# A change to a kernel

A Trainium2 kernel in raw Bass. Each change is traced through the code before it is run; then its result is given, and at the end why.

## The inputs

From the reference program:

~~~python
D_MODEL = 1024
BATCH = 1
SEQ = 256
DEPTH = 4
N_MIXERS = 3
N_GDN = (DEPTH + 2) // 3
N_SB = (DEPTH + 1) // 3
N_DSA = DEPTH // 3
D_FF = 2816
NORM_EPS = 1e-6
ROPE_THETA = 500000.0
Q_BLOCK = 128
GDN_HEADS = 8
GDN_HEAD_DIM = 128
GDN_DIM = GDN_HEADS * GDN_HEAD_DIM
GDN_CONV = 4
GDN_CHUNK = 64
GDN_IN = 4 * GDN_DIM + 2 * GDN_HEADS
SB_HEADS = 8
SB_HEAD_DIM = 128
SB_DIM = SB_HEADS * SB_HEAD_DIM
DSA_HEADS = 8
DSA_Q_RANK = 384
DSA_KV_RANK = 256
DSA_ROPE_DIM = 32
DSA_NOPE_DIM = 96
DSA_QK_DIM = DSA_ROPE_DIM + DSA_NOPE_DIM
DSA_V_DIM = 128
DSA_IDX_HEADS = 8
DSA_IDX_DIM = 64
DSA_TOPK_MAX = 256
DSA_IN = DSA_Q_RANK + DSA_KV_RANK + DSA_ROPE_DIM + DSA_IDX_DIM + DSA_IDX_HEADS
DEPTH_2 = 2
GRID_W = 64
CTX_LEN = 256
N_SUB = 3
NA_HEADS = 8
NA_HEAD_DIM = 64
NA_KH = 8
NA_KW = 16
ML_HEADS = 4
ML_HEAD_DIM = 128
ML_CHUNK = 128
ROPE_THETA_2 = 10000.0
SG_CHUNK = 128
SG_WIDTH = 2048
SG_GROUPS = 8
NA_WIDTH = NA_HEADS * NA_HEAD_DIM
ML_WIDTH = ML_HEADS * ML_HEAD_DIM
def setup_inputs(seed=0):
    out = dict(first_inputs(seed))
    for name, value in second_inputs(seed + 1).items():
        if name != "x":
            out[name + "_2"] = value
    return out
def setup_inputs(seed=0):
    import zlib
    import numpy as np
    out = dict(_drawn_inputs(seed))
    spreads = {}
    factors = {'dsa_cq_norm': 3.309,
     'dsa_ckv_norm': 8.0,
     'dsa_kidx_norm': 3.391,
     'na_rpb_2': 47.613,
     'ml_head_g_2': 8.0,
     'sg_ln_g_2': 8.0,
     'sg_ln_b_2': 40.959,
     'sg_b_s_2': 3.888}
    for name, (base, spread) in spreads.items():
        noise = np.random.default_rng([zlib.crc32(name.encode()), seed]).standard_normal(out[name].shape)
        drawn = base * np.exp(spread * noise) if base else spread * noise
        out[name] = jnp.asarray(drawn.astype(out[name].dtype))
    for name, factor in factors.items():
        out[name] = (out[name] * factor).astype(out[name].dtype)
    return out
~~~

## The kernel

This version passes the check below. Parts that the changes do not touch are left out, as marked.

~~~python
import math
import concourse.bass as bass
from concourse import mybir
from contextlib import ExitStack
FP32 = mybir.dt.float32
FP32R = mybir.dt.float32r
ALU = mybir.AluOpType
ACT = mybir.ActivationFunctionType
AX = mybir.AxisListType
P = 128
D = 1024
KD = D // P
T = 256
TT = T // P
FF = 2816
EPS = 1e-6
CH = 256
NCH = FF // CH
NFT = FF // P
RING = 3
# ... lines 21 to 26 left out
UPB = 3
PB = 512
PLAN = [("ffn", 0), ("gdn", 0), ("ffn", 1), ("ffn", 2), ("sb", 0), ("ffn", 3), ("ffn", 4), ("dsa", 0),
# ... lines 30 to 37 stand in the diff
    out, loads, mixer_loads, norms, ffns, updates, units, splits = [], 0, 0, 0, 0, 0, 0, 0
    for kind, n in PLAN:
        layer = sum(k in ("gdn", "sb", "dsa") for k, _ in PLAN[:len(out)])
        out.append(dict(kind=kind, n=n, load=loads, mixer_load=mixer_loads, norm=norms, layer=layer, ffn=ffns,
                        update=updates, unit=units, split=splits))
# ... lines 43 to 58 left out
ARENA = 19456
ROWS_DMAS = 16 * 6
C_IDENT = 0
C_NHALF = 128
C_ONES = 192
C_UPPER = 320
# ... lines 65 to 75 left out
NCONST = C_SBNEG + P
# ... lines 77 to 115 left out
def build(nc, A, out):
    ctx = ExitStack()
    def sb(name, shape):
        return ctx.enter_context(nc.sbuf_tensor(name, shape, FP32))
    def sem(name):
# ... lines 121 to 128 stand in the diff
    PARTS = TT * D + ARENA + UPB * T
    both = parts("parts", [P, PARTS])
# ... lines 131 to 133 left out
        def take(self, *shape):
            n = math.prod(shape)
            ap = both[:, self.at:self.at + n]
            self.at += n
            return ap.rearrange("p (a b) -> p a b", b=shape[1])
    pieces = Pieces()
    h_hi = pieces.take(KD, T)
    pieces.at = PARTS - 2 * GU_SLOTS * GU - 2 * UPB * D - 2 * UPB * T - KD * T
# ... lines 142 to 145 left out
    H_LO = pieces.at - TT * D
# ... lines 147 to 150 left out
    xn = sb("xn", [P, TT, D])
    ring = sb("ring", [P, RING, SLOT])
    x_sb = sb("x_sb", [P, TT, D])
    silu = sb("silu", [P, UPB, T])
    sumsq = sb("sumsq", [P, 2 * TT])
    rstd = sb("rstd", [P, TT])
    consts = sb("consts", [P, NCONST])
# ... lines 158 to 161 left out
    ps = ctx.enter_context(nc.psum_tensor("ps", [P, 8, PB], FP32))
    ident = consts[:, C_IDENT:C_IDENT + P]
# ... lines 164 to 169 left out
    load_done = [sem(f"load_done{i}") for i in range(RING)]
    load_used = sem("load_used")
# ... lines 172 to 178 left out
    up_done = sem("up_done")
# ... lines 180 to 187 left out
    gu_lower = sem("gu_lower")
# ... lines 189 to 191 left out
    h_split = sem("h_split")
    a_parts = sem("a_parts")
    out_done = sem("out_done")
    dve_step = sem("dve_step")
    act_step = sem("act_step")
    pool_step = sem("pool_step")
    class Steps:
        def __init__(self, sem):
            self.sem, self.count = sem, 0
        def done(self, eng, ins):
            self.count += 1
            ins.then_inc(self.sem, 1)
            eng.wait_ge(self.sem, self.count)
    dve_steps, act_steps, pool_steps = Steps(dve_step), Steps(act_step), Steps(pool_step)
    def wait_loaded(pe, load):
        pe.wait_ge(load_done[load % RING], 48 * (load // RING + 1))
    def wait_slot_free(sp, load):
        before = load - RING
        if before < 0:
            return
        at = [at for at in PLACES if at["load"] <= before and LOADS[at["kind"]]][-1]
        if at["kind"] == "ffn":
            sp.wait_ge(down_lower, NFT * at["ffn"] + 2 * (before - at["load"] + 1))
# ... lines 215 to 221 stand in the diff
                sp.wait_ge(even_ps, EVEN_ENDS[n - 1])
            else:
                sp.wait_ge(sgu_ps, min(6 * n, len(SGU)))
        else:
            before -= OWN_SIGNAL.get(at["kind"], 0)
            sp.wait_ge(load_used, at["mixer_load"] + before - at["load"] + 1)
    def slot(load):
        return ring[:, load % RING, :]
    def part(load, n):
        return ring[:, load % RING, n * PART:(n + 1) * PART]
    QUARTERS = [(t, h, slice(h * PB, (h + 1) * PB)) for t in range(TT) for h in range(2)]
    NQ = len(QUARTERS)
# ... lines 234 to 238 left out
        kind, n = at["kind"], at["n"]
# ... lines 240 to 249 left out
        row_load(sp, [a for a in PLACES if (a["kind"], a["n"]) == ROWED[n]][0])
    def square_act(act, at, q, k=0, src=x_sb):
        n = at["norm"] + k
        t, h, cols = QUARTERS[q]
# ... lines 254 to 269 left out
    def norm_act(act, at, k=0, src=x_sb):
# ... lines 271 to 275 left out
    def norm_pool(pool, at, k=0):
# ... lines 277 to 283 left out
        t, h, cols = QUARTERS[q]
# ... lines 285 to 294 left out
    def scale_rows(dve, at, t, src=x_sb):
# ... lines 296 to 312 left out
    def norm_dve(dve, at, after, src=x_sb):
# ... lines 314 to 324 left out
    def wait_h(pe, at, t):
        pe.wait_ge(hT_ready, h_before(at) + t + 1)
        pe.wait_ge(h_shifted, shifted_before(at) + t + 1)
# ... lines 328 to 330 left out
        t, h, _ = QUARTERS[q]
# ... lines 332 to 334 left out
    def modulate_dve(dve, at, q, scale, shift, k=0, dst=None):
# ... lines 336 to 347 left out
    def quarter_modulate_act(act, at, q, scale, shift, dst=None):
# ... lines 349 to 354 left out
        t, h, _ = QUARTERS[q]
# ... lines 356 to 361 left out
    def norm_copy_act(act, at):
        for q in range(NQ - 1):
            square_act(act, at, q)
        quarter_copy(act, at, 0)
        square_act(act, at, NQ - 1)
        quarter_copy(act, at, 2)
    def norm_copy_dve(dve, at):
        norm_dve(dve, at, lambda t: quarter_copy(dve, at, 2 * t + 1))
# ... lines 370 to 379 left out
    def norm_split_dve(dve, at):
        def lower_rows(t):
            for q in (2 * t, 2 * t + 1):
                h = q % 2
                dve.wait_ge(h_upper, NQ * at["split"] + q + 1)
                part_ = (slice(None), slice(4 * h, 4 * h + 4), slice(t * P, (t + 1) * P))
                nc.vector.tensor_tensor(h_lo[part_], turned_ps(q), h_hi[part_], ALU.subtract).then_inc(h_split, 1)
        norm_dve(dve, at, lower_rows)
    def row_products(dst, h_rows, w_u, w_l, k0=0, last=KD - 1):
        for n in range(w_u.shape[1]):
            k = k0 + n
            h_u, h_l = h_hi[:, k, h_rows], h_lo[:, k, h_rows]
            nc.tensor.matmul(dst, h_u, w_u[:, n, :], start=(k == 0), stop=False)
            nc.tensor.matmul(dst, h_u, w_l[:, n, :], start=False, stop=False)
            ins = nc.tensor.matmul(dst, h_l, w_u[:, n, :], start=False, stop=(k == last))
        return ins
    def column_products(dst, w_u, w_l, cols):
        for k in range(KD):
            nc.tensor.matmul(dst, w_u[:, k, cols], h_hi[:, k, :], start=(k == 0), stop=False)
            nc.tensor.matmul(dst, w_u[:, k, cols], h_lo[:, k, :], start=False, stop=False)
            ins = nc.tensor.matmul(dst, w_l[:, k, cols], h_hi[:, k, :], start=False, stop=(k == KD - 1))
        return ins
    def unit_parts(at, j):
        return (w.rearrange("p (k f) -> p k f", k=KD) for w in gu_buffers(at, j))
    def norm_pe(pe, at, t, k=0):
        n = at["norm"] + k
        for q in (2 * t, 2 * t + 1):
            pe.wait_ge(xn_ready, NQ * n + q + 1)
            for c in range(4):
                col = (4 * (q % 2) + c) * P
                ins = nc.tensor.transpose(ps[:, 4 + q, c * P:(c + 1) * P], xn[:, t, col:col + P], ident)
            ins.then_inc(turned, 1)
    def spin(n, bank=0):
# ... lines 413 to 472 left out
    def ffn_load(sp, at, first, it=None):
# ... lines 474 to 481 left out
        else:
            sp.wait_ge(down_lower, NFT * at["ffn"] + 2 * (first - RING + 1) + it * (2 * RING))
            col, chunk = first * CH + it * (RING * CH), it * RING + first
# ... lines 485 to 512 left out
    def is_ffn(at):
        return at is not None and at["kind"] == "ffn"
    def owner(at, j):
        return (next_step(at), j - UNITS[at["kind"]]) if j >= UNITS[at["kind"]] else (at, j)
# ... lines 517 to 527 stand in the diff
    def sides(ap):
        return ap.rearrange("p (s r) -> p s r", s=2)
# ... lines 530 to 535 left out
        return w[:, 0:GU // D, :].rearrange("p a d -> p (a d)")
    def unit_freed(at, j):
# ... lines 538 to 544 stand in the diff
    def count(n, it, step):
        return n if it is None else n + step * it
    def gu_upper_act(act, at, j, it=None):
        at, j = owner(at, j)
        g = unit_load(at, j)
        if j == 0 or g != unit_load(at, j - 1):
            act.wait_ge(load_done[g % RING], count(48 * (g // RING + 1), it, 48))
        if is_ffn(at) and j == THIRD:
            if at["ffn"]:
                act.wait_ge(down_done, NFT * at["ffn"])
# ... lines 555 to 557 left out
    def down_upper_act(act, at, j, it=None):
# ... lines 559 to 564 left out
    def gu_lower_dve(dve, at, j, it=None, sides_=slice(0, 2)):
        at, j = owner(at, j)
        upper, lower = (sides(w)[:, sides_, :] for w in gu_buffers(at, j))
        dve.wait_ge(gu_upper, count(at["unit"] + j + 1, it, 2 * RING))
        ins = nc.vector.tensor_tensor(lower, unit_raw(at, j)[:, sides_, :], upper, ALU.subtract)
        if sides_.stop == 2:
            ins.then_inc(gu_lower, 1)
    def down_lower_dve(dve, at, j, it=None):
# ... lines 573 to 576 left out
    def table(name):
        nc.scalar.preload_act_table_set(name)
# ... lines 579 to 621 left out
        def turn(b, it=None):
            pe.wait_ge(a_parts, count(f0 + 2 * b + 2, it, 2 * RING))
            for c in range(2):
                for t in range(TT):
                    ins = nc.tensor.transpose(ps[:, TURN_BANK, c * T + t * P:c * T + (t + 1) * P],
                                              silu[:, t, c * P:(c + 1) * P], ident)
            ins.then_inc(a_turned, 1)
# ... lines 629 to 666 left out
        elif last_step(at) in MIXERS and at["n"] < 8:
# ... lines 668 to 739 left out
        for q, (t, h, _) in enumerate(QUARTERS):
# ... lines 741 to 759 left out
        def silu_of(b, t, it):
            act.wait_ge(up_done, count(sums_done(at, b, t), it, 4 * RING))
            nc.scalar.activation(silu[:, t, :], ps[:, UP_BANK + t, 0:T], ACT.Silu).then_inc(silu_done, 1)
# ... lines 763 to 793 left out
        layer, j, cond, _ = GATES["ffn", at["n"]]
# ... lines 795 to 797 left out
        if not (last_step(at) in MIXERS or at is PLACES[0]):
# ... lines 799 to 859 left out
        done = [(tail_done, (NQ - 1) * at["ffn"] + q + 1) for q in range(NQ - 1)] + [(down_done, f0 + NFT)]
# ... lines 861 to 872 left out
    def add_to_x(dve, at, done, dst, factor, row=None, signal=None):
        for q, (t, h, cols) in enumerate(QUARTERS):
# ... lines 875 to 885 left out
    GH = 8
    mix_out_done = sem("mix_out_done")
    mix_in_ready = sem("mix_in_ready")
    class Carve:
        def __init__(self):
            self.at = 0
        def take(self, *shape):
            n = 1
            for s in shape:
# ... lines 895 to 901 stand in the diff
                ap = ap.rearrange("p (a b c) -> p a b c", b=shape[1], c=shape[2])
            return ap
    MIXERS = [a for a in PLACES if a["kind"] in ("gdn", "sb", "dsa", "even", "sgu")]
# ... lines 905 to 907 left out
    def w_out_sp(sp, at, first, w, tiles=KD, per_load=4):
# ... lines 909 to 915 left out
    def w_out_pe(pe, at, first, lhs, tiles=KD, per_load=4):
        if lhs is hT:
            pe.wait_ge(mix_in_ready, mix_in_before(at) + MIX_IN[at["kind"]])
        def matmul(k, q):
            t, h, _ = QUARTERS[q]
            g = at["load"] + first + k // per_load
            col = (k % per_load) * D + h * PB
            return nc.tensor.matmul(ps[:, q, :], lhs[:, k, t * P:(t + 1) * P], slot(g)[:, col:col + PB],
                                    start=(k == 0), stop=(k == tiles - 1), skip_group_check=True)
# ... lines 925 to 931 left out
        wait_loaded(pe, at["load"] + first + tiles // per_load - 1)
# ... lines 933 to 939 left out
        before = (NQ - 1) * MIXERS.index(at)
        return [(mix_out_done, before + q + 1) for q in range(NQ - 1)] + [end]
    def bc_last(ap, n):
        return ap[:, :, None].to_broadcast([P, ap.shape[1], n])
    def bc_mid(ap, n):
        return ap[:, None, :].to_broadcast([P, n, ap.shape[1]])
    def col(name, n=P):
        return consts[:, name:name + n]
    NQKV, LEVELS = 24, 7
# ... lines 949 to 965 stand in the diff
    g_g = g_small[:, 16:32]
    g_beta = g_small[:, 32:48]
    g_gc = g_small[:, 48:64]
# ... lines 969 to 971 left out
    g_t1 = g_small[:, 96:112]
    g_t2 = g_small[:, 112:128]
    g_ss = g_small[:, 128:160]
    g_oss = g_small[:, 160:176]
    g_A = g_small[:, 176:184]
# ... lines 977 to 989 stand in the diff
    gdn_ss = sem("gdn_ss")
    gdn_rs = sem("gdn_rs")
    gdn_n = sem("gdn_n")
    gdn_Tps = sem("gdn_Tps")
    gdn_T = sem("gdn_T")
    gdn_kd = sem("gdn_kd")
    gdn_prep = sem("gdn_prep")
    gdn_D = sem("gdn_D")
# ... lines 998 to 1021 left out
    def at_level(j, t, lv, hg):
        return len(SCHED) * HG * j + SCHED.index((t, lv)) * HG + hg + 1
# ... lines 1024 to 1047 stand in the diff
        j = at["n"]
        norm_pe(pe, at, 0)
        mod_rest_pe(pe, at)
        def turn(c):
            pe.wait_ge(gdn_silu, NQKV * j + c + 1)
            if NQKV * j + c >= 3:
                pe.wait_ge(gdn_tok, NQKV * j + c - 2)
            for t in range(TT):
# ... lines 1056 to 1128 stand in the diff
                h, cs = 4 * hg + h4, slice(h4 * P, (h4 + 1) * P)
# ... lines 1130 to 1151 stand in the diff
        def four(hg):
            return [(4 * hg + h4, slice(h4 * P, (h4 + 1) * P)) for h4 in range(4)]
# ... lines 1154 to 1206 left out
        for hg in range(HG):
# ... lines 1208 to 1212 left out
        for hg in range(HG):
# ... lines 1214 to 1218 left out
        for hg in range(HG):
# ... lines 1220 to 1222 left out
        for hg in range(HG):
# ... lines 1224 to 1228 left out
        for hg in range(HG):
# ... lines 1230 to 1232 left out
        for hg in range(HG):
# ... lines 1234 to 1243 left out
        def out_matmul(k, q):
            t, h, _ = QUARTERS[q]
# ... lines 1246 to 1263 left out
        for q in (2, 3):
            for k in range(4, KD):
                ins = out_matmul(k, q)
            ins.then_inc(mix_out_done if q == 2 else load_used, 1)
    def heads_to_hT_pe(pe, src, ready, before, turned_sem):
        for t in range(TT):
            pe.wait_ge(ready, before + t + 1)
            for h in range(2):
                for c in range(4):
                    ins = nc.tensor.transpose(ps[:, 4 + 2 * t + h, c * P:(c + 1) * P],
                                              src[:, t, (4 * h + c) * P:(4 * h + c + 1) * P], ident)
                ins.then_inc(turned_sem, 1)
    def gdn_act(act, at):
# ... lines 1277 to 1285 stand in the diff
                                 scale=g_cw[:, j, 3 * NQKV + c:3 * NQKV + c + 1]).then_inc(gdn_tap, 1)
        def silu_of(c):
            act.wait_ge(gdn_conv, NQKV * j + c + 1)
            if NQKV * j + c >= 3:
                act.wait_ge(gdn_flip, NQKV * j + c - 2)
            nc.scalar.activation(silu[:, c % 3, :], aT[:, c % 3, :], ACT.Silu).then_inc(gdn_silu, 1)
        def to_tok(c):
            act.wait_ge(gdn_flip, NQKV * j + c + 1)
# ... lines 1294 to 1342 stand in the diff
                act.wait_ge(gdn_Wps, at_level(j, t, lv, hg))
                if last >= 0:
# ... lines 1345 to 1347 left out
        def copy_u(t):
            for hg in range(HG):
                act.wait_ge(gdn_ups, 4 * j + 2 * t + hg + 1)
                nc.scalar.activation(g_tok[:, t, 2 * D + hg * GW:2 * D + (hg + 1) * GW],
                                     ps[:, (6 if t == 0 else 4) + hg, :], ACT.Copy).then_inc(gdn_u, 1)
# ... lines 1353 to 1356 left out
        for hg in range(HG):
            act.wait_ge(gdn_Sps, 2 * j + hg + 1)
            nc.scalar.activation(g_S[:, 4 * hg:4 * hg + 4, :], ps[:, 6 + hg, :].rearrange("p (h c) -> p h c", c=P),
                                 ACT.Copy).then_inc(gdn_S, 1)
        copy_u(1)
        for q, (t, h, _) in enumerate(QUARTERS):
            act.wait_ge(gdn_oT, 4 * j + q + 1)
            nc.scalar.activation(hT[:, 4 * h:4 * h + 4, t * P:(t + 1) * P], turned_ps(q), ACT.Copy,
                                 scale=g_ng[:, j:j + 1]).then_inc(mix_in_ready, 1)
# ... lines 1366 to 1374 stand in the diff
            for back in (1, 2, 3):
                ins = nc.vector.scalar_tensor_tensor(out=acc[:, back:T], in0=x_c[:, 0:T - back],
                                                     scalar=w[3 - back], in1=acc[:, back:T],
                                                     op0=ALU.mult, op1=ALU.add)
                if back < 3:
                    step(dve, ins)
# ... lines 1381 to 1391 stand in the diff
            nc.vector.tensor_tensor(qk, qk, bc_last(g_ss[:, 16 * t:16 * t + 16], P), ALU.mult).then_inc(gdn_n, 1)
        def values(t):
            v = g_tok[:, t, 2 * D:3 * D].rearrange("p (h d) -> p h d", d=P)
            step(dve, nc.vector.tensor_tensor(v, v, bc_last(g_beta[:, 8 * t:8 * t + 8], P), ALU.mult))
# ... lines 1396 to 1402 stand in the diff
                                              ALU.add))
            nc.vector.tensor_tensor(wide(g_V[:, g, :]), wide(g_V[:, g, :]), bc_mid(col(C_CNEG), 4), ALU.subtract)\
                .then_inc(gdn_D, 1)
        def lower(g):
            t, hg = GROUPS[g]
            nc.vector.tensor_tensor(g_L[:, g, :], g_V[:, g, :], ps[:, 4 * t + hg, :], ALU.mult).then_inc(gdn_L, 1)
# ... lines 1409 to 1423 stand in the diff
                g = HG * t + hg
                Ti, V = g_Ti[:, g, :], g_V[:, g, :]
# ... lines 1426 to 1430 left out
                else:
                    dve.wait_ge(gdn_TV, at_merge(j, t, lv, hg))
                    if lv < LEVELS - 1:
# ... lines 1434 to 1462 stand in the diff
        differences(2)
        dve.wait_ge(gdn_Tps, 8 * j + 4)
# ... lines 1465 to 1473 stand in the diff
        group(3)
        for t, lv in SCHED[1:-1]:
            update(t, lv)
        for hg in range(HG):
            dve.wait_ge(gdn_ops, 4 * j + hg + 1)
            nc.vector.tensor_copy(xn[:, 0, hg * GW:(hg + 1) * GW], ps[:, 2 + hg, :]).then_inc(gdn_o, 1)
# ... lines 1480 to 1494 left out
        for hg in range(HG):
# ... lines 1496 to 1503 left out
        for hg in range(HG):
# ... lines 1505 to 1536 left out
    car = Carve()
    car.take(TT * D + T, 1)
    s_t, s_lb, s_lf, s_att = (car.take(3, SC) for _ in range(4))
    car.at = H_LO - TT * D - 16 * T
# ... lines 1541 to 1599 left out
        def values(h):
            att, bank = s_att[:, h % 3, :], ps[:, 4 + h % 2, :]
            pe.wait_ge(sb_e, h + 1)
            pe.wait_ge(sb_vs, 4)
            if h >= 2:
                pe.wait_ge(mix_in_ready, mix_in_before(at) + h - 1)
            v = [s_v[:, t, h * P:(h + 1) * P] for t in range(TT)]
            nc.tensor.matmul(bank[:, 0:T], v[0], att[:, 0:T], start=True, stop=False)
            nc.tensor.matmul(bank[:, P:T], v[1], att[:, T:SC], start=False, stop=True).then_inc(sb_o, 1)
# ... lines 1609 to 1680 left out
    car = Carve()
# ... lines 1682 to 1695 left out
    car = Carve()
# ... lines 1697 to 1975 left out
        def step(ins):
            dve_steps.done(dve, ins)
# ... lines 1978 to 2031 left out
        for t, cols in ((0, slice(0, P)), (1, slice(P, SC))):
# ... lines 2033 to 2063 left out
        def step(ins):
            pool_steps.done(pool, ins)
# ... lines 2066 to 2085 left out
    MC = 2 * P
# ... lines 2087 to 2108 left out
    GATES = {("ffn", 8): (0, 0, 1, 0.5), ("ffn", 9): (0, 0, 0, 0.5), ("even", 0): (0, 1, 0, 1.0),
# ... lines 2110 to 2118 left out
        layer, j, cond, _ = GATES[at["kind"], at["n"]]
# ... lines 2120 to 2137 left out
        def load_a(first, it=None):
            col = (6 * f + 2 * first) * P if it is None else it * MC + (6 * f + 2 * first) * P
            pool.dma_start(m_w[0], w[0][:, :, bass.ds(col, MC)]).then_inc(m_loaded[0], 32)
        def load_b(first, it=None):
# ... lines 2142 to 2166 left out
        for n, (chunk, cond, at_u) in enumerate(M_PIECES):
# ... lines 2168 to 2188 left out
        for n, (chunk, cond, at_u) in enumerate(M_PIECES):
# ... lines 2190 to 2242 left out
    car = Carve()
# ... lines 2244 to 2323 left out
        w_out_pe(pe, at, 6, sg_u, tiles=SGT)
# ... lines 2325 to 2342 left out
    def squares(t):
        return xn[:, :, :].rearrange("p t d -> p (t d)")
    def sgu_dve(dve, at):
        step = dve_steps.done
# ... lines 2347 to 2378 left out
    NH, NDH, GRID = 8, 64, 64
    MH, MW = 4, P
    MX = MW + 1
    car = Carve()
# ... lines 2383 to 2396 left out
    car = Carve()
# ... lines 2398 to 2652 left out
        units = 2 * NH
        def unit(u):
            h, t = divmod(u, 2)
            return h, t, slice((h % 2) * NDH, (h % 2 + 1) * NDH)
# ... lines 2657 to 2719 left out
        for n, (q, _, _, _, dst, func, factor) in enumerate(EVEN):
# ... lines 2721 to 2747 left out
        units = 2 * NH
# ... lines 2749 to 2769 left out
        step = dve_steps.done
# ... lines 2771 to 2789 left out
        step(dve, nc.vector.scalar_tensor_tensor(out=e_gl, in0=e_ga, scalar=0.0, in1=e_gl,
                                                 op0=ALU.min, op1=ALU.subtract))
# ... lines 2792 to 2910 left out
        units = 2 * NH
# ... lines 2912 to 3002 left out
~~~

## The check

Each version is built for the chip and then run in the instruction-level simulator with its race detector on. The run must end, and the outputs must be finite and agree with the reference within bounds. A version can fail by a data race, a semaphore race, a deadlock, NaN or inf, wrong values, a read of memory that it has not written, or a refusal by the build. The simulator fills memory that was never written with NaN and refuses most reads of bytes that still belong to an earlier tile.

## Change 1, to the kernel above

~~~diff
--- before.py
+++ after.py
@@ -30,8 +30,8 @@
         ("ffn", 5), ("ffn", 6), ("gdn", 1), ("ffn", 7), ("ffn", 8), ("final", 0), ("ffn", 9), ("even", 0),
         ("ffn", 10), ("ffn", 11), ("sgu", 0), ("ffn", 12), ("final", 1)]
 LOADS = {"ffn": NCH, "gdn": 8, "sb": 6, "dsa": 5, "even": 7, "sgu": 10, "final": 0}
-OWN_SIGNAL = {"gdn": 4, "sb": 4, "even": 5, "sgu": 6}
-UNITS = {"ffn": NFT, "sb": 12}
+OWN_SIGNAL = {"gdn": 6, "sb": 4, "even": 5, "sgu": 6}
+UNITS = {"ffn": NFT, "gdn": 16, "sb": 12}
 CTX_FFN = 8
 NORMS = {"ffn": 1, "gdn": 1, "sb": 1, "dsa": 1, "even": 2, "sgu": 1, "final": 0}
 def places():
@@ -121,8 +121,8 @@
         return ctx.enter_context(nc.semaphore(name))
     with ExitStack() as shared:
         hT = shared.enter_context(nc.sbuf_tensor("hT", [P, KD, T], FP32))
-        arena = shared.enter_context(nc.sbuf_tensor("arena", [P, ARENA], FP32))
-        aT = shared.enter_context(nc.sbuf_tensor("aT", [P, UPB, T], FP32))
+        arena = shared.enter_context(nc.sbuf_tensor("arena", [P, ARENA + UPB * T], FP32))
+    aT = arena[:, ARENA:ARENA + UPB * T].rearrange("p (a b) -> p a b", b=T)
     def parts(name, shape):
         return ctx.enter_context(nc.sbuf_tensor(name, shape, FP32R))
     GU = 2 * KD * P
@@ -215,7 +215,7 @@
         elif before - at["load"] < OWN_SIGNAL.get(at["kind"], 0):
             n = before - at["load"] + 1
             if at["kind"] == "gdn":
-                sp.wait_ge(gdn_qkv, NQKV * at["n"] + 6 * n)
+                sp.wait_ge(gu_lower, at["unit"] + GDN_FREED[n - 1])
             elif at["kind"] == "sb":
                 sp.wait_ge(gu_lower, at["unit"] + 3 * n)
             elif at["kind"] == "even":
@@ -517,11 +517,15 @@
     def has_units(at):
         return at is not None and at["kind"] in UNITS
     def unit_load(at, j):
+        if at["kind"] == "gdn":
+            return at["load"] + (j + 1) // 3
         return at["load"] + j // (2 if is_ffn(at) else 3)
     def unit_raw(at, j):
         g = unit_load(at, j)
         if is_ffn(at):
             return sides(ring[:, g % RING, 0:2 * PART])[:, :, (j % 2) * HALF_PART:(j % 2 + 1) * HALF_PART]
+        if at["kind"] == "gdn":
+            return sides(part(g, j if j < 2 else (j - 2) % 3))
         return sides(part(g, j % 3))
     def down_raw(g, j):
         return ring[:, g % RING, 2 * PART + (j % 2) * D:2 * PART + (j % 2 + 1) * D]
@@ -538,7 +542,7 @@
         if j < 0:
             at = [a for a in PLACES[:PLACES.index(at)] if a["kind"] in UNITS][-1]
             j += UNITS[at["kind"]]
-        first = is_ffn(at) and j < 2
+        first = at["kind"] in ("ffn", "gdn") and j < 2
         return 2 * at["unit"] + (3 + j if first else 2 * j + 2)
     def sums_done(at, b, t):
         return 2 * at["unit"] + (2 + 2 * t if b == 0 else 4 * b + 3 + t)
@@ -895,7 +899,7 @@
                 n *= s
             ap = arena[:, self.at:self.at + n]
             self.at += n
-            assert self.at <= ARENA
+            assert self.at <= ARENA + UPB * T
             if len(shape) == 2:
                 ap = ap.rearrange("p (a b) -> p a b", b=shape[1])
             if len(shape) == 3:
@@ -949,17 +953,22 @@
     HG = 2
     GW = 4 * P
     car = Carve()
+    g_z = car.take(TT, D)
+    g_wu, g_wl = (both[:, 2 * TT * D + n * KD * 16:2 * TT * D + (n + 1) * KD * 16].rearrange("p (k c) -> p k c", c=16)
+                  for n in range(2))
+    car.take(T, 1)
+    g_T = car.take(16, T)
+    g_V, g_QK = (car.take(TT * HG, GW) for _ in range(2))
     g_tok = car.take(TT, 3 * D)
-    g_T = car.take(16, T)
-    g_z = car.take(TT, D)
+    assert car.at == H_LO
+    g_S = car.take(GH, P)
     g_W, g_C0 = (car.take(HG, GW) for _ in range(2))
-    g_V, g_QK = (car.take(TT * HG, GW) for _ in range(2))
-    g_S = car.take(GH, P)
     gate_row = sb("gate_row", [P, D])
     g_C = [g_C0[:, 0, :], g_C0[:, 1, :], gate_row[:, 0:GW], gate_row[:, GW:2 * GW]]
     g_L = hT[:, :, :].rearrange("p k t -> p (k t)").rearrange("p (g c) -> p g c", c=GW)
     g_Ti = xn[:, :, :].rearrange("p t d -> p (t d)").rearrange("p (g c) -> p g c", c=GW)
-    g_sq = g_T[:, 0:8, :].rearrange("p c t -> p (c t)")
+    g_sq = xn[:, :, :].rearrange("p t d -> p (t d)")
+    g_gT = silu[0:16, 2, :]
     g_osq = g_W[:, :, :].rearrange("p g c -> p (g c)")
     g_small = sb("g_small", [P, 256])
     g_in = g_small[:, 0:16]
@@ -977,13 +986,14 @@
     g_rows = sb("g_rows", [P, 2, 16])
     g_cw = cols_T[:, :, 0:96]
     g_ng = cols_T[:, 0, 96:98]
-    gdn_qkv = sem("gdn_qkv")
+    gdn_gw = sem("gdn_gw")
+    gdn_gT = sem("gdn_gT")
+    gdn_sq = sem("gdn_sq")
     gdn_tap = sem("gdn_tap")
     gdn_conv = sem("gdn_conv")
     gdn_silu = sem("gdn_silu")
     gdn_flip = sem("gdn_flip")
     gdn_tok = sem("gdn_tok")
-    gdn_zps = sem("gdn_zps")
     gdn_z = sem("gdn_z")
     gdn_gps = sem("gdn_gps")
     gdn_gates = sem("gdn_gates")
@@ -1024,24 +1034,33 @@
     MERGES = [(t, lv) for t, lv in SCHED if lv]
     def at_merge(j, t, lv, hg):
         return len(MERGES) * HG * j + MERGES.index((t, lv)) * HG + hg + 1
+    GDN_UNITS = [("z", 0), ("z", 1)] + [("c", n) for n in range(9)] + [("z", 2), ("c", 9), ("z", 3), ("c", 10), ("c", 11)]
+    GDN_FREED = [3, 5, 8, 11, 14, 16]
+    def chunk_done(at, c):
+        return 2 * at["unit"] + 2 * GDN_UNITS.index(("c", c // 2)) + c % 2 + 1
+    def z_done(at, q, t):
+        if q < 2:
+            return 2 * at["unit"] + 2 * t + q + 1
+        return 2 * at["unit"] + 2 * GDN_UNITS.index(("z", q)) + t + 1
+    def z_bank(q, t):
+        return ((0, 2), (3, 7))[q // 2][t]
+    def gate_raw(at):
+        return part(at["load"], 2)[:, 0:KD * 16].rearrange("p (k c) -> p k c", c=16)
     def gdn_sp_(sp, at):
         w = A["gdn_w_in"][at["n"]].rearrange("(k p) c -> p k c", p=P)
         def cols(g, n, c, width=CH):
             return sp.dma_start(part(g, n)[:, 0:KD * width].rearrange("p (k c) -> p k c", k=KD),
                                 w[:, :, c:c + width])
-        for n in range(4):
+        for n in range(6):
             g = at["load"] + n
             wait_slot_free(sp, g)
-            for m in range(3):
-                cols(g, m, (3 * n + m) * CH).then_inc(load_done[g % RING], 16)
-        g = at["load"] + 4
-        wait_slot_free(sp, g)
-        for m in range(3):
-            cols(g, m, 3 * D + m * CH).then_inc(load_done[g % RING], 16)
-        g = at["load"] + 5
-        wait_slot_free(sp, g)
-        cols(g, 0, 3 * D + 3 * CH).then_inc(load_done[g % RING], 16)
-        cols(g, 1, 4 * D, 16).then_inc(load_done[g % RING], 32)
+            units = [u for u in range(len(GDN_UNITS)) if unit_load(at, u) == g]
+            for m, u in enumerate(units):
+                kind, q = GDN_UNITS[u]
+                cols(g, m, q * CH + (3 * D if kind == "z" else 0))\
+                    .then_inc(load_done[g % RING], 32 if n == 5 and m == 1 else 16)
+            if n == 0:
+                cols(g, 2, 4 * D, 16).then_inc(load_done[g % RING], 16)
         w_out_sp(sp, at, 6, A["gdn_w_out"][at["n"]])
         next_row_sp(sp, at)
     def gdn_pe(pe, at):
@@ -1056,73 +1075,87 @@
                 ins = nc.tensor.transpose(ps[:, 4 + c % 3, t * P:(t + 1) * P],
                                           silu[:, c % 3, t * P:(t + 1) * P], ident)
             ins.then_inc(gdn_flip, 1)
-        def qkv(c, a, b):
-            w = part(at["load"] + c // 6, c % 6 // 2).rearrange("p (k c) -> p k c", k=KD)
-            for k in range(KD):
-                ins = nc.tensor.matmul(ps[:, c % 3, a:b], w[:, k, (c % 2) * P:(c % 2 + 1) * P], hT[:, k, a:b],
-                                       start=(k == 0), stop=(k == KD - 1))
-            return ins
-        for c in range(NQKV):
-            if c % 6 == 0:
-                wait_loaded(pe, at["load"] + c // 6)
+        def chunk(u, c):
             if NQKV * j + c >= 3:
                 pe.wait_ge(gdn_conv, NQKV * j + c - 2)
-            if c == 0:
-                wait_h(pe, at, 0)
-                qkv(0, 0, P)
-                qkv(1, 0, P)
-                norm_pe(pe, at, 1)
-                wait_h(pe, at, 1)
-            qkv(c, P if c < 2 else 0, T).then_inc(gdn_qkv, 1)
-            if c >= 2:
-                turn(c - 2)
+            if c in (0, 2):
+                pe.wait_ge(gdn_z, 4 * j + 1 + c // 2)
+            column_products(ps[:, c % 3, 0:T], *unit_parts(at, u), slice((c % 2) * P, (c % 2 + 1) * P))\
+                .then_inc(up_done, 1)
+        def z(u, q, t):
+            row_products(ps[:, z_bank(q, t), (q % 2) * CH:(q % 2 + 1) * CH], slice(t * P, (t + 1) * P),
+                         *unit_parts(at, u)).then_inc(up_done, 1)
+        def gates():
+            pe.wait_ge(gdn_gw, 2 * j + 2)
+            column_products(ps[0:16, 6, 0:T], g_wu, g_wl, slice(0, 16)).then_inc(gdn_gps, 1)
+        def gates_turned():
+            pe.wait_ge(gdn_gT, j + 1)
+            for t in range(TT):
+                ins = nc.tensor.transpose(ps[:, 7, t * 16:(t + 1) * 16], g_gT[:, t * P:(t + 1) * P],
+                                          consts[0:16, C_IDENT:C_IDENT + 16])
+            ins.then_inc(gdn_gps, 1)
+        def gates_summed():
+            pe.wait_ge(gdn_gates, 6 * j + 3)
+            for t in range(TT):
+                nc.tensor.matmul(ps[:, 7, 64 + 8 * t:72 + 8 * t], col(C_UPPER), g_g[:, 8 * t:8 * t + 8],
+                                 start=True, stop=True)
+            nc.tensor.matmul(ps[:, 7, 80:88], col(C_ONES), g_g[:, 0:8], start=True, stop=True).then_inc(gdn_gates, 1)
+        for t in range(TT):
+            pe.wait_ge(h_split, NQ * at["split"] + 2 * t + 2)
+            for q in range(2):
+                if t == 0:
+                    pe.wait_ge(gu_lower, at["unit"] + q + 1)
+                z(q, q, t)
+                if t == 0 and q == 0:
+                    norm_pe(pe, at, 1)
+        gates()
+        for u in range(2, len(GDN_UNITS)):
+            kind, n = GDN_UNITS[u]
+            pe.wait_ge(gu_lower, at["unit"] + u + 1)
+            if kind == "z":
+                if n == 2:
+                    pe.wait_ge(gdn_gates, 6 * j + 5)
+                for t in range(TT):
+                    z(u, n, t)
+                continue
+            for c in (2 * n, 2 * n + 1):
+                chunk(u, c)
+                if c == 0:
+                    gates_turned()
+                if c == 5:
+                    gates_summed()
+                if c >= 2:
+                    turn(c - 2)
         turn(NQKV - 2)
-        turn(NQKV - 1)
-        pe.wait_ge(gdn_conv, NQKV * (j + 1))
-        pe.wait_ge(gdn_tok, NQKV * (j + 1))
-        wait_loaded(pe, at["load"] + 4)
-        wait_loaded(pe, at["load"] + 5)
-        w = part(at["load"] + 5, 1)[:, 0:16 * KD].rearrange("p (k c) -> p k c", k=KD)
-        for t in range(TT):
-            for k in range(KD):
-                ins = nc.tensor.matmul(ps[:, 7, t * 16:(t + 1) * 16], hT[:, k, t * P:(t + 1) * P], w[:, k, :],
-                                       start=(k == 0), stop=(k == KD - 1))
-        ins.then_inc(gdn_gps, 1)
-        def z(q):
-            w = part(at["load"] + 4 + q // 3, q % 3).rearrange("p (k c) -> p k c", k=KD)
-            for t in range(TT):
-                for k in range(KD):
-                    ins = nc.tensor.matmul(ps[:, 2 * t + q // 2, (q % 2) * CH:(q % 2 + 1) * CH],
-                                           hT[:, k, t * P:(t + 1) * P], w[:, k, :],
-                                           start=(k == 0), stop=(k == KD - 1))
-                if q % 2:
-                    ins.then_inc(gdn_zps, 1)
-            if q == 2:
-                ins.then_inc(load_used, 1)
-        def to_rows(t):
+        def to_rows(n):
+            t, q = divmod(n, 4)
             pe.wait_ge(gdn_n, TT * j + t + 1)
-            for q in range(4):
-                n = 4 * t + q
-                if n >= 2:
-                    pe.wait_ge(gdn_T, 8 * j + n - 1)
-                for c in range(4):
-                    ins = nc.tensor.transpose(ps[:, 4 + n % 2, c * P:(c + 1) * P],
-                                              g_tok[:, t, (4 * q + c) * P:(4 * q + c + 1) * P], ident)
-                ins.then_inc(gdn_Tps, 1)
+            if n < 2:
+                pe.wait_ge(gdn_tok, NQKV * j + NQKV - 2 + n)
+            else:
+                pe.wait_ge(gdn_T, 8 * j + n - 1)
+            for c in range(4):
+                ins = nc.tensor.transpose(ps[:, 4 + n % 2, c * P:(c + 1) * P],
+                                          g_tok[:, t, (4 * q + c) * P:(4 * q + c + 1) * P], ident)
+            ins.then_inc(gdn_Tps, 1)
         def spread(g):
             t, hg = GROUPS[g]
-            if g:
-                pe.wait_ge(gdn_D, 4 * j + g)
+            if g == 0:
+                pe.wait_ge(gdn_z, 4 * j + 4)
+            elif g == 1:
+                pe.wait_ge(gdn_tok, NQKV * (j + 1))
+            else:
+                pe.wait_ge(gdn_D, 4 * j + g - 1)
             for h4 in range(4):
                 h = 8 * t + 4 * hg + h4
-                ins = nc.tensor.matmul(ps[:, 6, h4 * P:(h4 + 1) * P], g_g[:, h:h + 1].to_broadcast([P, P]),
+                ins = nc.tensor.matmul(ps[:, 7 - g % 2, h4 * P:(h4 + 1) * P], g_g[:, h:h + 1].to_broadcast([P, P]),
                                        col(C_UPPER), start=True, stop=True)
             ins.then_inc(gdn_prep, 1)
         def group(g):
             t, hg = GROUPS[g]
             pe.wait_ge(gdn_T, 8 * j + 4 * (t + 1))
             if t == 0:
-                pe.wait_ge(gdn_z, 4 * j + 2 * hg + 2)
+                pe.wait_ge(gdn_conv, NQKV * (j + 1))
             else:
                 pe.wait_ge(gdn_D, 4 * (j + 1))
             for h4 in range(4):
@@ -1130,22 +1163,18 @@
                 q_h, k_h = (g_T[:, h + o, t * P:(t + 1) * P] for o in (0, GH))
                 nc.tensor.matmul(ps[:, 4 * t + hg, cs], k_h, k_h, start=True, stop=True)
                 ins = nc.tensor.matmul(ps[:, 4 * t + 2 + hg, cs], k_h, q_h, start=True, stop=True)
-            ins.then_inc(load_used if g == 3 else gdn_prep, 1)
-        z(0)
-        z(1)
-        pe.wait_ge(gdn_gates, 6 * j + 3)
-        for t in range(TT):
-            nc.tensor.matmul(ps[:, 7, 64 + 8 * t:72 + 8 * t], col(C_UPPER), g_g[:, 8 * t:8 * t + 8],
-                             start=True, stop=True)
-        nc.tensor.matmul(ps[:, 7, 80:88], col(C_ONES), g_g[:, 0:8], start=True, stop=True).then_inc(gdn_gates, 1)
+            ins.then_inc(gdn_prep, 1)
         spread(0)
         to_rows(0)
-        z(2)
+        to_rows(1)
+        turn(NQKV - 1)
+        to_rows(2)
+        to_rows(3)
         spread(1)
-        to_rows(1)
+        for n in range(4, 8):
+            to_rows(n)
         spread(2)
         group(0)
-        z(3)
         spread(3)
         for g in range(1, 4):
             group(g)
@@ -1277,9 +1306,10 @@
         j = at["n"]
         act.wait_ge(gains_ready, 6)
         act.wait_ge(rows_loaded, ROWS_DMAS)
-        norm_copy_act(act, at)
+        nc.scalar.activation(g_wu, gate_raw(at), ACT.Copy).then_inc(gdn_gw, 1)
+        norm_split_act(act, at)
         def tap(c):
-            act.wait_ge(gdn_qkv, NQKV * j + c + 1)
+            act.wait_ge(up_done, chunk_done(at, c))
             if NQKV * j + c >= 3:
                 act.wait_ge(gdn_silu, NQKV * j + c - 2)
             nc.scalar.activation(aT[:, c % 3, :], ps[:, c % 3, 0:T], ACT.Copy,
@@ -1294,49 +1324,76 @@
             nc.scalar.activation(g_tok[:, :, c * P:(c + 1) * P],
                                  ps[:, 4 + c % 3, 0:T].rearrange("p (t c) -> p t c", t=TT), ACT.Copy)\
                 .then_inc(gdn_tok, 1)
-        for c in range(NQKV + 2):
-            if c < NQKV:
+        def z_silu(h, t):
+            act.wait_ge(up_done, z_done(at, 2 * h + 1, t))
+            nc.scalar.activation(g_z[:, t, h * PB:(h + 1) * PB], ps[:, z_bank(2 * h, t), :], ACT.Silu)\
+                .then_inc(gdn_z, 1)
+        def squares(t):
+            if t:
+                act.wait_ge(gdn_ss, 4 * j + t)
+            else:
+                act.wait_ge(gdn_tok, NQKV * j + 16)
+            nc.scalar.activation(g_sq, g_tok[:, t, 0:2 * D], ACT.Square).then_inc(gdn_sq, 1)
+        def gate_exps():
+            table("natural_log_exp_and_others")
+            act.wait_ge(gdn_gates, 6 * j + 1)
+            nc.scalar.activation(g_beta, ps[:, 7, 0:32].rearrange("p (t c) -> p t c", t=TT)[:, :, 0:8], ACT.Exp,
+                                 scale=-1.0)
+            act_steps.done(act, nc.scalar.activation(g_t1, g_in, ACT.Abs))
+            act_steps.done(act, nc.scalar.activation(g_t2, g_t1, ACT.Exp, scale=-1.0))
+            nc.scalar.activation(g_A, g_rows[:, j, 8:16], ACT.Exp)
+            nc.scalar.activation(g_t1, g_t2, ACT.Ln, bias=1.0).then_inc(gdn_gates, 1)
+            table("silu_and_others")
+        def to_rows(n):
+            t, q = divmod(n, 4)
+            act.wait_ge(gdn_Tps, 8 * j + n + 1)
+            nc.scalar.activation(g_T[:, 4 * q:4 * q + 4, t * P:(t + 1) * P],
+                                 ps[:, 4 + n % 2, :].rearrange("p (c i) -> p c i", c=4), ACT.Copy).then_inc(gdn_T, 1)
+        z_silu(0, 0)
+        gu_upper_act(act, at, 2)
+        z_silu(0, 1)
+        gu_upper_act(act, at, 3)
+        act.wait_ge(gdn_gps, 2 * j + 1)
+        nc.scalar.activation(g_gT, ps[0:16, 6, 0:T], ACT.Copy).then_inc(gdn_gT, 1)
+        for u in range(2, len(GDN_UNITS)):
+            kind, n = GDN_UNITS[u]
+            if 3 < u + 1 < len(GDN_UNITS):
+                gu_upper_act(act, at, u + 1)
+            if kind == "z" and n == 2:
+                squares(0)
+            if kind == "z" and n == 3:
+                z_silu(1, 0)
+                z_silu(1, 1)
+            for c in (2 * n, 2 * n + 1) if kind == "c" else ():
                 tap(c)
-            if 1 <= c <= NQKV:
-                silu_of(c - 1)
-            if c >= 2:
-                to_tok(c - 2)
-        def z_half(h):
-            table("silu_and_others")
-            for t in range(TT):
-                act.wait_ge(gdn_zps, 4 * j + 2 * h + t + 1)
-                nc.scalar.activation(g_z[:, t, h * PB:(h + 1) * PB], ps[:, 2 * t + h, :], ACT.Silu).then_inc(gdn_z, 1)
-        def to_rows(t):
-            for q in range(4):
-                n = 4 * t + q
-                act.wait_ge(gdn_Tps, 8 * j + n + 1)
-                nc.scalar.activation(g_T[:, 4 * q:4 * q + 4, t * P:(t + 1) * P],
-                                     ps[:, 4 + n % 2, :].rearrange("p (c i) -> p c i", c=4), ACT.Copy).then_inc(gdn_T, 1)
+                if c == 0:
+                    gate_exps()
+                if c >= 1:
+                    silu_of(c - 1)
+                if c >= 2:
+                    to_tok(c - 2)
+                if c == 18:
+                    squares(1)
+        to_tok(NQKV - 2)
+        to_rows(0)
+        silu_of(NQKV - 1)
+        to_rows(1)
+        to_tok(NQKV - 1)
+        to_rows(2)
+        to_rows(3)
         def decay(g):
             act.wait_ge(gdn_D, 4 * j + g + 1)
             nc.scalar.activation(g_QK[:, g, :], g_QK[:, g, :], ACT.Exp)
             nc.scalar.activation(g_V[:, g, :], g_V[:, g, :], ACT.Exp, scale=-1.0).then_inc(gdn_E, 1)
         table("natural_log_exp_and_others")
-        act.wait_ge(gdn_gates, 6 * j + 1)
-        nc.scalar.activation(g_beta, ps[:, 7, 0:32].rearrange("p (t c) -> p t c", t=TT)[:, :, 0:8], ACT.Exp,
-                             scale=-1.0)
-        act_steps.done(act, nc.scalar.activation(g_t1, g_in, ACT.Abs))
-        act_steps.done(act, nc.scalar.activation(g_t2, g_t1, ACT.Exp, scale=-1.0))
-        nc.scalar.activation(g_A, g_rows[:, j, 8:16], ACT.Exp)
-        nc.scalar.activation(g_t1, g_t2, ACT.Ln, bias=1.0).then_inc(gdn_gates, 1)
         act.wait_ge(gdn_gates, 6 * j + 5)
         nc.scalar.activation(g_kd, g_t2[:, 0:8], ACT.Exp)
         nc.scalar.activation(g_eg, g_gc, ACT.Exp).then_inc(gdn_gates, 1)
-        to_rows(0)
         decay(0)
-        z_half(0)
-        to_rows(1)
-        table("natural_log_exp_and_others")
-        decay(1)
-        decay(2)
-        z_half(1)
-        table("natural_log_exp_and_others")
-        decay(3)
+        for n in range(4, 8):
+            to_rows(n)
+        for g in range(1, 4):
+            decay(g)
         def copy_W(t, lv):
             last = MERGES.index((t, lv)) - 1
             for hg in range(HG):
@@ -1366,9 +1423,11 @@
     def gdn_dve(dve, at):
         j = at["n"]
         dve.wait_ge(rows_loaded, ROWS_DMAS)
-        norm_copy_dve(dve, at)
+        norm_split_dve(dve, at)
         step = dve_steps.done
-        for c in range(NQKV):
+        dve.wait_ge(gdn_gw, 2 * j + 1)
+        nc.vector.tensor_tensor(g_wl, gate_raw(at), g_wu, ALU.subtract).then_inc(gdn_gw, 1)
+        def conv(c):
             dve.wait_ge(gdn_tap, NQKV * j + c + 1)
             w = [g_cw[:, j, tap * NQKV + c:tap * NQKV + c + 1] for tap in range(4)]
             acc, x_c = aT[:, c % 3, :], ps[:, c % 3, 0:T]
@@ -1381,11 +1440,10 @@
             ins.then_inc(gdn_conv, 1)
         def wide(ap):
             return ap.rearrange("p (h c) -> p h c", c=P)
-        def squares(t):
-            step(dve, nc.vector.tensor_tensor(g_sq, g_tok[:, t, 0:2 * D], g_tok[:, t, 0:2 * D], ALU.mult))
+        def sums(t):
+            dve.wait_ge(gdn_sq, 2 * j + t + 1)
             nc.vector.tensor_reduce(g_ss[:, 16 * t:16 * t + 16], g_sq.rearrange("p (c d) -> p c d", d=P), AX.X,
                                     ALU.add).then_inc(gdn_ss, 1)
-            dve.wait_ge(gdn_ss, 4 * j + t + 1)
         def unit(t):
             dve.wait_ge(gdn_rs, 4 * j + t + 1)
             qk = g_tok[:, t, 0:2 * D].rearrange("p (c d) -> p c d", d=P)
@@ -1396,7 +1454,7 @@
         def differences(g):
             t, hg = GROUPS[g]
             cols = slice(8 * t + 4 * hg, 8 * t + 4 * hg + 4)
-            dve.wait_ge(gdn_prep, 7 * j + (g + 1 if g < 3 else 5))
+            dve.wait_ge(gdn_prep, 8 * j + (g + 1 if g < 3 else 5))
             step(dve, nc.vector.tensor_tensor(wide(g_V[:, g, :]), wide(ps[:, 6, :]), bc_last(g_gc[:, cols], P),
                                               ALU.subtract))
             step(dve, nc.vector.tensor_tensor(wide(g_QK[:, g, :]), wide(g_V[:, g, :]), bc_mid(col(C_EARLIER), 4),
@@ -1409,15 +1467,11 @@
         def group(g):
             t, hg = GROUPS[g]
             cols = slice(8 * t + 4 * hg, 8 * t + 4 * hg + 4)
-            if g < 3:
-                dve.wait_ge(gdn_prep, 7 * j + (4 if g == 0 else 5 + g))
-            else:
-                dve.wait_ge(load_used, at["mixer_load"] + 2)
+            dve.wait_ge(gdn_prep, 8 * j + (4 if g == 0 else 5 + g))
             dve.wait_ge(gdn_E, 4 * j + g + 1)
             step(dve, nc.vector.tensor_tensor(wide(g_V[:, g, :]), wide(g_V[:, g, :]), bc_last(g_beta[:, cols], P),
                                               ALU.mult))
-            if g:
-                lower(g)
+            lower(g)
             step(dve, nc.vector.tensor_tensor(g_QK[:, g, :], g_QK[:, g, :], ps[:, 4 * t + 2 + hg, :], ALU.mult))
         def update(t, lv):
             for hg in range(HG):
@@ -1434,29 +1488,47 @@
                         step(dve, nc.vector.tensor_tensor(Ti, Ti, ps[:, 2 + hg, :], ALU.subtract))
                     V = level_part(V, lv)
                     nc.vector.tensor_tensor(V, V, level_part(ps[:, 4 + hg, :], lv), ALU.subtract).then_inc(gdn_V, 1)
+        def gate_input():
+            dve.wait_ge(gdn_gps, 2 * j + 2)
+            gates = ps[:, 7, 0:32].rearrange("p (t c) -> p t c", t=TT)
+            nc.vector.tensor_tensor(g_in.rearrange("p (t h) -> p t h", t=TT), gates[:, :, 8:16],
+                                    bc_mid(g_rows[:, j, 0:8], TT), ALU.add).then_inc(gdn_gates, 1)
+        def gate_logs():
+            dve.wait_ge(gdn_gates, 6 * j + 2)
+            step(dve, nc.vector.tensor_scalar(g_beta, g_beta, 1.0, None, ALU.add))
+            step(dve, nc.vector.reciprocal(g_beta, g_beta))
+            step(dve, nc.vector.scalar_tensor_tensor(out=g_g, in0=g_in, scalar=0.0, in1=g_t1, op0=ALU.max, op1=ALU.add))
+            nc.vector.scalar_tensor_tensor(out=g_g.rearrange("p (t h) -> p t h", t=TT),
+                                           in0=g_g.rearrange("p (t h) -> p t h", t=TT), scalar=-1.0,
+                                           in1=bc_mid(g_A, TT), op0=ALU.mult, op1=ALU.mult).then_inc(gdn_gates, 1)
+        def gate_sums():
+            dve.wait_ge(gdn_gates, 6 * j + 4)
+            step(dve, nc.vector.tensor_copy(g_gc, ps[:, 7, 64:80]))
+            nc.vector.tensor_tensor(g_t2[:, 0:8], ps[:, 7, 80:88], g_gc[:, 0:8], ALU.subtract).then_inc(gdn_gates, 1)
+        gu_lower_dve(dve, at, 2)
+        gu_lower_dve(dve, at, 3)
+        for u in range(2, len(GDN_UNITS)):
+            kind, n = GDN_UNITS[u]
+            if 3 < u + 1 < len(GDN_UNITS):
+                gu_lower_dve(dve, at, u + 1)
+            if kind == "z":
+                (sums if n == 2 else unit)(0)
+            for c in (2 * n, 2 * n + 1) if kind == "c" else ():
+                if c == 0:
+                    gate_input()
+                conv(c)
+                if c == 3:
+                    gate_logs()
+                if c == 7:
+                    gate_sums()
+                if c == 19:
+                    sums(1)
+                if c == 21:
+                    unit(1)
+        differences(0)
+        differences(1)
         dve.wait_ge(gdn_tok, NQKV * (j + 1))
-        squares(0)
-        dve.wait_ge(gdn_gps, j + 1)
-        gates = ps[:, 7, 0:32].rearrange("p (t c) -> p t c", t=TT)
-        nc.vector.tensor_tensor(g_in.rearrange("p (t h) -> p t h", t=TT), gates[:, :, 8:16],
-                                bc_mid(g_rows[:, j, 0:8], TT), ALU.add).then_inc(gdn_gates, 1)
-        squares(1)
-        dve.wait_ge(gdn_gates, 6 * j + 2)
-        step(dve, nc.vector.tensor_scalar(g_beta, g_beta, 1.0, None, ALU.add))
-        step(dve, nc.vector.reciprocal(g_beta, g_beta))
-        step(dve, nc.vector.scalar_tensor_tensor(out=g_g, in0=g_in, scalar=0.0, in1=g_t1, op0=ALU.max, op1=ALU.add))
-        nc.vector.scalar_tensor_tensor(out=g_g.rearrange("p (t h) -> p t h", t=TT),
-                                       in0=g_g.rearrange("p (t h) -> p t h", t=TT), scalar=-1.0,
-                                       in1=bc_mid(g_A, TT), op0=ALU.mult, op1=ALU.mult).then_inc(gdn_gates, 1)
-        unit(0)
         values(0)
-        dve.wait_ge(gdn_gates, 6 * j + 4)
-        step(dve, nc.vector.tensor_copy(g_gc, ps[:, 7, 64:80]))
-        nc.vector.tensor_tensor(g_t2[:, 0:8], ps[:, 7, 80:88], g_gc[:, 0:8], ALU.subtract).then_inc(gdn_gates, 1)
-        differences(0)
-        unit(1)
-        values(1)
-        differences(1)
         dve.wait_ge(gdn_gates, 6 * j + 6)
         step(dve, nc.vector.scalar_tensor_tensor(out=g_nb, in0=g_beta[:, 8:16], scalar=-1.0, in1=g_eg[:, 8:16],
                                                  op0=ALU.mult, op1=ALU.mult))
@@ -1465,9 +1537,8 @@
         k0 = g_tok[:, 0, D:2 * D].rearrange("p (h d) -> p h d", d=P)
         nc.vector.tensor_tensor(k0, k0, bc_last(g_kd, P), ALU.mult).then_inc(gdn_kd, 1)
         group(0)
-        dve.wait_ge(gdn_prep, 7 * j + 5)
-        lower(0)
         differences(3)
+        values(1)
         group(1)
         update(*SCHED[0])
         group(2)
~~~

### Trace

1. The hunks in order.
   - `OWN_SIGNAL["gdn"]` goes 4 to 6 and `UNITS` gains `"gdn": 16`: ring slots and unit counts.
   - `aT` becomes the tail of `arena`; the carve limit grows by `UPB * T`.
   - `wait_slot_free` uses `gu_lower` with `GDN_FREED`; `unit_load`, `unit_raw` and `unit_freed` get gdn cases.
   - The gdn carve is reordered; `g_wu`, `g_wl`, `g_sq`, `g_gT` are placed.
   - `gdn_qkv` and `gdn_zps` go; `gdn_gw`, `gdn_gT`, `gdn_sq` come.
   - `gdn_sp_` loads 16 units in 6 slots plus the gate weights.
   - `gdn_pe`: split products on `up_done`, gates in banks 6 and 7, z in `z_bank`, `spread` into `ps[:, 7 - g % 2, ...]`.
   - `gdn_act`: z silu, squares, gate exps and row copies are moved.
   - `gdn_dve`: `sums`, gate pieces, `differences`, `group`, with `gdn_prep` counted by 8.

2. Loads. `unit_load` gives (j + 1) // 3: units 0,1 in slot 0; 2–4 in 1; 5–7 in 2; 8–10 in 3; 11–13 in 4; 14,15 in 5. Slot 0 also takes the gate weights at part 2, so three DMAs of 16 make 48. Slot 5 increments by 16 and 32, again 48. `GDN_FREED = [3, 5, 8, 11, 14, 16]`: slot 0 needs its two units plus one more. Unit 2's lower part is issued after the `g_wl` subtraction, which reads the gate weights on the same queue, so 3 covers it, and `g_wu`'s ACT read is ordered through `gdn_gw`. Load counts agree.

3. Carve. `g_z` 2048, take(T,1) 256, `g_T` 4096, `g_V` and `g_QK` 2048 each, `g_tok` 6144: 16640. `assert car.at == H_LO` depends partly on lines left out; with h_lo placed just before the last UPB*T pair and h_hi, 22272 − 1536 − 2048 − 2048 = 16640, so it is consistent. `g_wu`/`g_wl` need 2 × 8 × 16 = 256, exactly the gap. `g_S`, `g_W`, `g_C0` then run to 19712, under 20224. They overlap h_lo and the first 256 columns of `aT`, both dead by the merge phase.

4. Early PE. z(0) and z(1) write banks 0 and 2; `chunk` waits `gdn_z` 4j+1 at c = 0 and 4j+2 at c = 2, the two silu reads of those banks. Gates write bank 6 after the last `h_split` wait, so the DVE has finished with that bank's turned rows. `gates_turned` writes bank 7 after `gdn_gT`. `g_gT` is silu slot 2; `silu_of(2)` follows chunk 2, and matmuls complete in program order as the Trainium skill's TensorE page states, so the transposes reading `g_gT` are finished. No fault here.

5. Gate chain. `gdn_gates` goes: 1 gate_input, 2 gate_exps, 3 gate_logs, 4 gates_summed, 5 gate_sums, 6 the late exps. PE waits 3 after chunk 5, and DVE raises it after conv(3), which needs only chunk 3. PE's z 2 waits 5, raised after conv(7), with chunks up to 17 ahead of it. No cycle.

6. `gdn_prep` count. PE issues spread(0)=1, spread(1)=2, spread(2)=3, group(0)=4, spread(3)=5, groups 1–3 = 6, 7, 8. `differences` waits g+1 for g < 3 and 5 for g = 3; `group` waits 4, then 5+g. All eight agree.

7. Which bank holds the spread? The writer is `nc.tensor.matmul(ps[:, 7 - g % 2, h4 * P:(h4 + 1) * P], ...)`: g=0 bank 7, g=1 bank 6, g=2 bank 7, g=3 bank 6. The reader, whose line the diff leaves as context, is `wide(g_V[:, g, :]), wide(ps[:, 6, :])`: bank 6 for every g. Only the line above it changed, to 8 * j. So differences(0) reads bank 6 although its data is in bank 7. Does anything else put group 0's data in bank 6? Nothing printed does: bank 6 is written by gates, by `turn(c)` for c % 3 == 2 and by odd spreads.

8. Is that misplaced read ordered against the writers of bank 6? PE after spread(0) runs to_rows(0), to_rows(1), then `turn(NQKV - 1)`, which for c = 23 writes `ps[:, 4 + 23 % 3, ...]`, bank 6, columns 0–255. Its waits are `gdn_silu` 24j+24 and `gdn_tok` 24j+21. `silu_of(23)` needs `gdn_conv` 24, which the DVE raises before differences(0). differences(0) itself waits `gdn_prep` 8j+1, raised before turn(23). Neither waits for the other: a PE write of bank 6 beside a DVE read of it.

9. The next writer, spread(1), waits only `gdn_tok` 24(j+1), also free of `gdn_D`. So its write of all 512 columns of bank 6 is likewise unordered with differences(0). ACT's `to_tok(23)` reads bank 6 in the same stretch. The Trainium skill's PSUM page says two engines on one bank and quadrant at once collide, reads included.

10. Later trips. spread(3) waits `gdn_D` 4j+2 and writes bank 6; differences(2) waits `gdn_prep` 3 and reads bank 6, its completion being `gdn_D` 4j+3. Unordered again. For g = 1 and g = 3 the bank matches. The missing `gdn_D` wait on spread(1) would be sound if differences(0) read bank 7; the printed line does not.

11. Could stale bytes be NaN instead? Bank 6 was fully written by `norm_pe` (q = 2, columns 0–511), so the read is of written, finite words. Group 0's decay would then be built from transposed tokens, giving wrong values, and large ones could overflow an exponential, but the unordered pairs stand on every schedule.

12. Weighing: loads, carve and counts hold. The bank mismatch yields both wrong decays and several unordered PE-write/DVE-read pairs on bank 6; the detector should report the first of these before any output is compared. Forecast: a data race on PSUM bank 6 between differences(0) and turn(23) or spread(1).

Verdict before the run: it fails with a data race (chance of passing: 3 in 100).

### Result

The version failed with a data race.

~~~text
PsumBankConflict: PSUM bank conflict (core 0): PE WRITE(ps) and the earlier DVE READ(ps) both use PSUM bank 6, partitions 0-31, and nothing orders them: the earlier instruction is DVE instruction #303 and engine PE is only synchronized with DVE instructions through #302.
Prior Instruction I-6283 : DVE TensorTensor wait:S[gdn_prep]>=1 out=[dt.float32@arena_set+6400:[[20224, 128], [1, 512]]] in=[dt.float32@ps_set+3072:[[4096, 128], [1, 512]], dt.float32@g_small_set+48:[[256, 128], [1, 4], [0, 128]]] op=AluOpType.subtract  update:S[dve_step]++1
Current Instruction I-14379 :  PE Matmult wait:S[gdn_tok]>=21 out=[dt.float32@ps_set+3072:[[4096, 128], [1, 128]]] in=[dt.float32@consts_set:[[3488, 128], [1, 128]], dt.float32@silu_set+512:[[768, 128], [1, 128]]] start_tensor_calc=True stop_tensor_calc=True is_transpose=True tile_size=(128, 128) tile_position=(0, 0) 
~~~

## Trying a fix

Steps 7 and 8 found it: DVE #303 (I-6283, waiting gdn_prep>=1) is the subtraction of differences(0) on ps+3072, bank 6, and PE I-14379 (gdn_tok>=21) is turn(23). The reader must take the bank that spread(g) wrote, 7 - g % 2.

~~~diff
--- before.py
+++ after.py
@@ -1456,5 +1456,5 @@
             cols = slice(8 * t + 4 * hg, 8 * t + 4 * hg + 4)
             dve.wait_ge(gdn_prep, 8 * j + (g + 1 if g < 3 else 5))
-            step(dve, nc.vector.tensor_tensor(wide(g_V[:, g, :]), wide(ps[:, 6, :]), bc_last(g_gc[:, cols], P),
+            step(dve, nc.vector.tensor_tensor(wide(g_V[:, g, :]), wide(ps[:, 7 - g % 2, :]), bc_last(g_gc[:, cols], P),
                                               ALU.subtract))
             step(dve, nc.vector.tensor_tensor(wide(g_QK[:, g, :]), wide(g_V[:, g, :]), bc_mid(col(C_EARLIER), 4),
~~~

differences(0) and differences(2) now read bank 7, the others bank 6. spread(2) waits gdn_D 4j+1 and spread(3) waits 4j+2, so each bank is rewritten only after its reader; spread(1) follows all gdn_tok copies. group(2) and group(3) wait for all four differences. No count or size changes. The remaining risk is a second fault in the moved code or left-out lines that the first race hid. Chance of passing: 85 in 100.

The patched version passed the check.

The pass shows that the check found no further ordering fault behind the bank mismatch and that the outputs agree with the reference within its bounds; the patched version was not run on a chip. The patch cures the fault: groups 0 and 2 now read the words that `spread` wrote for them. It adds no wait and gives up no part of the change, so the two-bank alternation stays. The printed code shows no other reader of a spread to mend.

## Why change 1 failed

The rule is that a consumer takes the bank its producer wrote, and that two engines' accesses to one bank and quadrant are ordered, whichever columns they touch. It rests on the checker's message and on the Trainium skill's PSUM page. Before the change every `spread` wrote bank 6, all turns preceded `spread(0)`, and each later `spread` waited for `gdn_D` 4j + g. A chip would use the wrong bank's contents, and that page says colliding engines raise an error and corrupt reads.

The trace in hindsight. The forecast of a data race was right. Steps 7 and 8 decided it: the first found the mismatch, the second the pair that the check reported. Step 7 is false where it lists that bank 6 "is written by gates, by `turn(c)` for c % 3 == 2 and by odd spreads": `group(2)` also writes it (4 + 2 + 0 = 6), and so does `norm_pe` for q = 2, as step 11 says. The finding stands.

Step 3's `H_LO` sum rested on left-out lines, and it puts one 2048 down to `h_hi`: the printed `H_LO = pieces.at - TT * D` subtracts it as `TT * D`, and `h_hi` is taken before `pieces.at` is moved. The message confirms the row of 20224 and `g_V` at 6400.

The further pairs in steps 9 and 10 were not reported in a run, since the check stopped at the first; the patched version lacks them, because groups 0 and 2 then read bank 7. The wrong values of step 11 were not reached by a run.

To carry over. When a change alternates the PSUM bank a producer writes, check that every consumer, including lines the diff leaves as context, computes the same bank, and that relaxed waits still order the bank's other writers.
